# A change to a kernel

A Trainium2 kernel in raw Bass for eight cores. Each change is traced through the code before it is run; then its result is given, and at the end why.

## The inputs

From the reference program:

~~~python
D_MODEL = 2048
BATCH = 8
SEQ = 2048
DEPTH = 1
CHUNK = 64
SUB_CHUNK = 16
N_SUB = CHUNK // SUB_CHUNK
A_HEADS = 8
A_HEAD_DIM = 128
A_WIDTH = A_HEADS * A_HEAD_DIM
B_HEADS = 4
B_KEY_DIM = 128
B_VAL_DIM = 256
B_KEY_WIDTH = B_HEADS * B_KEY_DIM
B_VAL_WIDTH = B_HEADS * B_VAL_DIM
GK_RANK = 16
GATE_LOGIT_NORMALIZER = 16.0
IN_WIDTH = 4 * A_WIDTH + 2 * B_KEY_WIDTH + 2 * B_VAL_WIDTH + GK_RANK + 2 * D_MODEL
FFN_HIDDEN = -(-(8 * D_MODEL) // (3 * 256)) * 256
N_MOD = 6
EPS = 1e-6
kernel_name = "hgrn2_gla_parallel_hybrid_adaln"
def setup_inputs(seed: int = 0) -> dict:
    key = jax.random.key(seed)
    ks = jax.random.split(key, 20)
    D, L = D_MODEL, DEPTH
    def nrm(k, shape, s):
        return jax.random.normal(k, shape, jnp.float32) * s
    return {
        "x": nrm(ks[0], (BATCH, SEQ, D), 1.0),
        "c": nrm(ks[1], (BATCH, D), 1.0),
        "w_ada": nrm(ks[2], (L, D, N_MOD * D), 0.5 * D ** -0.5),
        "b_ada": nrm(ks[3], (L, N_MOD * D), 0.01),
        "norm1_w": 1.0 + nrm(ks[4], (L, D), 0.02),
        "w_in": nrm(ks[5], (L, D, IN_WIDTH), D ** -0.5),
        "w_gk2": nrm(ks[6], (L, GK_RANK, B_KEY_WIDTH), GK_RANK ** -0.5),
        "b_gk2": nrm(ks[7], (L, B_KEY_WIDTH), 0.01),
        "lb_param": nrm(ks[8], (L + 1, A_WIDTH), 0.5),
        "a_norm_w": 1.0 + nrm(ks[9], (L, A_HEAD_DIM), 0.02),
        "b_norm_w": 1.0 + nrm(ks[10], (L, B_VAL_DIM), 0.02),
        "w_up_a": nrm(ks[11], (L, A_WIDTH, D), A_WIDTH ** -0.5),
        "w_up_b": nrm(ks[12], (L, B_VAL_WIDTH, D), B_VAL_WIDTH ** -0.5),
        "w_o": nrm(ks[13], (L, D, D), D ** -0.5),
        "norm2_w": 1.0 + nrm(ks[14], (L, D), 0.02),
        "w_ffn_in": nrm(ks[15], (L, D, 2 * FFN_HIDDEN), D ** -0.5),
        "w_ffn_out": nrm(ks[16], (L, FFN_HIDDEN, D), FFN_HIDDEN ** -0.5),
        "final_norm_w": 1.0 + nrm(ks[17], (D,), 0.02),
    }
~~~

## The kernel

This version passes the check below. Parts that the changes do not touch are left out, as marked.

~~~python
import numpy as np
import concourse.bass as bass
import concourse.mybir as mybir
from concourse.bass_utils import run_bass_kernel_spmd
from contextlib import ExitStack
F32 = mybir.dt.float32
BF16 = mybir.dt.bfloat16
AF = mybir.ActivationFunctionType
ALU = mybir.AluOpType
D = 2048
T = 2048
ST = 1024
# ... lines 13 to 19 stand in the diff
SM_N2 = 112
SM_NF = 128
SM_LB0 = 144
SM_LB1 = 152
SM_ANW = 160
SM_BNW = 161
SM_BGK = 163
SM_C = 167
SM_LO = 183
NSM = 184
WOF = 16 * KB
HT = 44 * KB
MG = 76 * KB
Y = 108 * KB
Z = 140 * KB
class Count:
    def __init__(self, sem):
        self.sem, self.n, self.value = sem, 0, {}
    def up(self, *key):
        self.n += 1
        self.value[key] = self.n
        return self.sem, 1
    def landed(self, *key):
        self.n += 16
        self.value[key] = self.n
        return self.sem, 16
class Still:
    def matmul(self, *a, **k):
        return self
    transpose = activation = tensor_tensor = tensor_scalar = scalar_tensor_tensor = matmul
    tensor_copy = tensor_tensor_scan = memset = dma_start = then_inc = matmul
class Engine:
    def __init__(self, e):
        self.e, self.met = e or Still(), {}
        self.counting = e is None
    def wait_ge(self, count, *key):
        if self.counting:
            return
        v = count.value[key]
        if self.met.get(count, 0) < v:
            self.e.wait_ge(count.sem, v)
            self.met[count] = v
class Banks:
    def __init__(self, K):
        self.K, self.free = K, {}
    def take(self, pe, b, key, *free):
        if b in self.free:
            pe.wait_ge(*self.free[b])
        self.free[b] = free
        self.K.bank[key] = b
        return self.K.ps[b]
    def hold(self, b, *free):
        self.free[b] = free
class Plan:
    pass
def half(t, hf):
    return t[:, hf * 512:hf * 512 + 512]
def col(t, i):
    return t[:, i:i + 1]
def blocks(t, c):
    return t.rearrange("p (n t) -> p n t", t=c)
def mac(pe, p, pairs, first=True, last=True, again=False):
    ins = None
    for i, (w, r) in enumerate(pairs):
        ins = pe.e.matmul(p, w, r, start=first and i == 0, stop=last and i == len(pairs) - 1, skip_group_check=again)
    return ins
def chunk(w, k):
    return w[:, k * 128:k * 128 + 128]
def plan(nc, es):
    K = Plan()
    def din(name, shape):
        return nc.dram_tensor(name, list(shape), F32, kind="ExternalInput").ap()
    K.xT = din("xT", [16, 128, T])
    K.smalls_d = din("smalls", [128, NSM])
    K.c_d = din("c_row", [1, D])
    K.wgk2_d = din("wgk2", [128, 512])
    K.wgkl_d = din("wgkl", [128, 512])
    K.cst_d = din("cst", [128, 384])
    K.w_adc_d = din("w_ada_c", [32, 128, 2048])
    K.w_ada_d = din("w_ada_l", [64, 128, 2048])
    K.w_in_d = din("w_in_l", [56, 128, 2048])
    K.w_m_d = din("w_m_l", [16, 128, 4096])
    K.w_v_d = din("w_v_l", [16, 128, 2048])
    K.w_upa_d = din("w_upa_l", [16, 128, 1024])
    K.w_upb_d = din("w_upb_l", [16, 128, 1024])
    K.w_o_d = din("w_o_l", [8, 128, 2048])
    K.w_op_d = din("w_op_l", [4, 128, 4096])
    K.w_fi_d = din("w_fi_l", [44, 128, 4096])
    K.w_fp_d = din("w_fp_l", [3, 8, 128, 3072])
    K.w_fo_d = din("w_fo_l", [16, 128, 1024])
    K.outT = nc.dram_tensor("outT", [16, 128, T], F32, kind="ExternalOutput").ap()
    SB = es.enter_context(nc.sbuf_tensor("SB", [128, 207 * KB // 4], F32))
    PS = [es.enter_context(nc.psum_tensor(f"PS{i}", [128, 512], F32)) for i in range(8)]
    K.ps = [p[:, :] for p in PS]
    K.psb = [p[:, :].bitcast(BF16) for p in PS]
# ... lines 115 to 118 left out
    K.sb = sb
    at = [0]
# ... lines 121 to 124 left out
    K.cst = const(384, BF16)
    K.ident, K.m64, K.m128 = K.cst[:, 0:128], K.cst[:, 128:256], K.cst[:, 256:384]
    K.cm64, K.cm128 = const(512, BF16), const(512, BF16)
    K.onesA, K.onesB, K.onesD = const(128, BF16), const(128, BF16), const(128, F32)
    K.smalls = const(NSM, F32)
    at[0] = (at[0] + 511) // 512 * 512
    K.pers = [const(128, F32) for _ in range(8)] + [const(256, F32) for _ in range(4)]
    K.modr, K.mod = const(96, F32), const(96, F32)
    K.a1, K.a2, K.gt1h, K.bsc1 = [const(16, F32) for _ in range(4)]
    K.alpha, K.beta, K.nbeta, K.lbt = [const(8, F32) for _ in range(4)]
    K.nbgk = const(4, F32)
    K.ebl = [const(16, F32) for _ in range(3)]
    assert at[0] <= 15 * KB, at[0]
    K.slot = [sb(WOF + i * 4096, 2048, BF16) for i in range(6)]
    K.pair = [sb(WOF + i * 8192, 4096, BF16) for i in range(3)]
    K.hT = [sb(HT + 2 * KB * k, 1024, BF16) for k in range(16)]
    K.mg = [sb(MG + 2 * KB * k, 1024, BF16) for k in range(16)]
    K.yT = [sb(Y + 2 * KB * k, 1024, BF16) for k in range(16)]
    K.xres = [sb(Z + 4 * KB * k if k < 8 else Y + 4 * KB * (k - 8), 1024, F32) for k in range(16)]
    K.cond = sb(40 * KB, 2048, BF16)
    K.c_row = sb(MG + 24 * KB, 2048, F32, parts=1)
    K.onesr = sb(206 * KB, 128, F32, parts=1)
    K.ccol = sb(MG + 20 * KB, 16, BF16)
    K.adar = [sb(172 * KB + 4 * KB * i, 2048, BF16) for i in range(8)]
    K.xall = [sb(Y + 4 * KB * k, 1024, F32) for k in range(16)]
    K.rs0 = sb(MG, 1024, F32)
    K.q0 = [sb(MG + 4 * KB + 4 * KB * i, 1024, F32) for i in range(4)]
    K.eighth = [sb(WOF + 8 * KB + 2 * KB * i, 1024, BF16) for i in range(8)]
    K.part = {}
    for i, c in enumerate(EARLY):
        K.part[c] = sb((MG + 18 * KB + 4 * KB * i) if 0 < i < 3 else Y + 4 * KB * max(0, i - 2), 1024, F32)
    K.th = [sb(MG + 2 * KB * i, 512, F32) for i in range(2)]
    K.b = [sb(MG + 4 * KB + 2 * KB * i, 512, F32) for i in range(2)]
    K.eb = [sb(MG + 8 * KB + 2 * KB * i, 512, F32) for i in range(3)]
    K.enb = [sb(MG + 14 * KB + 2 * KB * i, 512, F32) for i in range(2)]
    K.sq = [sb(MG + 18 * KB + 2 * KB * i, 512, F32) for i in range(2)]
    K.wgk2 = sb(MG + 22 * KB, 512, F32)
    K.wgkl = sb(MG + 24 * KB, 512, BF16)
    K.wg = [sb(MG + 25 * KB, 512, BF16), sb(MG + 26 * KB, 512, BF16)]
    K.gkl = [sb(MG + 27 * KB, 512, BF16), sb(MG + 28 * KB, 512, BF16)]
    K.gkh = sb(MG + 29 * KB, 512, BF16)
    K.adax = [sb(MG + 22 * KB, 2048, BF16), sb(MG + 18 * KB, 2048, BF16)]
    K.yt = [sb(192 * KB, 512, F32), sb(MG + 30 * KB, 512, F32)]
    K.v = [sb(194 * KB, 4096, BF16), sb(Z + 10 * KB, 4096, BF16)]
    K.B0 = [sb(172 * KB + 2 * KB * i, 1024, BF16) for i in range(3)]
    K.B2 = [sb(178 * KB + 2 * KB * i, 1024, BF16) for i in range(3)]
    K.B5 = [sb(Z + 2 * KB * i, 1024, BF16) for i in range(3)]
    K.B1 = [sb(202 * KB + 2 * KB * i, 1024, BF16) for i in range(2)]
    K.B4 = [sb(184 * KB + 2 * KB * i, 1024, BF16) for i in range(4)]
    K.S = [sb(Z + 18 * KB + 2 * KB * i, 512, F32) for i in range(3)]
    K.Sbf = [sb(Z + 24 * KB + KB * i, 512, BF16) for i in range(4)]
    K.B7 = [sb(Z + 28 * KB + KB * i, 512, BF16) for i in range(2)]
    K.B8 = [sb(Z + 30 * KB + KB * i, 512, BF16) for i in range(2)]
    K.rs = [sb(Z + 6 * KB + 2 * KB * i, 512, F32) for i in range(2)]
    K.tha = [sb(172 * KB + 2 * KB * i, 512, F32) for i in range(2)]
    K.thb = [sb(176 * KB + 2 * KB * i, 512, F32) for i in range(4)]
    K.pa = [sb(184 * KB + 2 * KB * i, 512, F32) for i in range(4)]
    K.pb = [sb(192 * KB + 2 * KB * i, 512, F32) for i in range(2)]
    K.ms = [sb(196 * KB + 2 * KB * i, 1024, BF16) for i in range(4)]
    K.upw = [sb(Z + (24 + 2 * n) * KB, 1024, BF16) for n in range(4)]
    K.mnew = [sb(Z + KB * i, 512, BF16) for i in range(24)]
    K.accD = sb(HT, 1024, F32)
    K.rsD = sb(190 * KB, 1024, F32)
    K.dq = [sb(HT + 8 * KB + 2 * KB * i, 512, F32) for i in range(3)]
    K.dt = [sb(182 * KB + 2 * KB * i, 512, F32) for i in range(4)]
    K.os = [sb(194 * KB + 2 * KB * i, 1024, BF16) for i in range(4)]
    K.ot = [sb(o * KB, 512, F32) for o in (188, 190, 192, 74)]
    K.onew = [[sb(o + KB * i, 512, BF16) for i in range(8)] for o in (HT + 14 * KB, HT + 22 * KB, 172 * KB, 180 * KB)]
    K.wextra = [sb(o, 2048, BF16) for o in (202 * KB, HT + 4 * KB)]
    K.actT = [sb(172 * KB + 2 * KB * j, 1024, BF16) for j in range(12)]
    K.ft = [sb(196 * KB + 2 * KB * i, 512, F32) for i in range(4)]
# ... lines 196 to 229 left out
def late(s, c):
    return s == 0 and c in EARLY
RIGHTS = (8, 48, 4, 40)
def head_steps(s, positions=False):
# ... lines 234 to 269 left out
    def front_a(i):
# ... lines 271 to 286 left out
        for hf in range(2):
            event(at + 10 + 3 * hf, 'scan', n, hf)
            event(at + 23 + 2 * hf, 'b0', n, hf)
            event(at + 28 + 2 * hf, 'k1', n, hf)
            event(max(at + 32, pos[0]) + 5 + hf, 'b2', n, hf)
        block('g', n, 24 + i, 'sg')
    def front_b(i):
# ... lines 294 to 302 left out
        for hf in range(2):
            event(at + 26 + 8 * hf, 'bk', n, hf, 36 + i)
            event(at + 36 + 8 * hf, 'k1', n, hf)
        block('q', n, 32 + i, 'bq')
        block('g', n, 48 + 2 * i, 'sg')
        block('g2', n, 49 + 2 * i, 'sg2')
    vstart = 0
    for i in range(8):
        n = 12 * s + i
        if not (s == 0 and i == 1):
            front_a(i)
        if s == 0 and i == 0:
            front_a(1)
        if i % 4 == 0:
            vstart = values(4 * s + i // 4)
            base = max(base, vstart + 104)
        else:
            base = max(base, pos[0])
        tail(n, A, 12)
        base += 96
    piece(('gkl', s, 0), 4)
    event(pos[0], 'gc', s, 0)
    piece(('gkl', s, 1), 4)
    event(pos[0], 'gc', s, 1)
    for i in range(4):
        n = 12 * s + 8 + i
        if i % 2 == 0:
            vstart = values(4 * s + 2 + i // 2)
            base = max(base, vstart + 80)
        front_b(i)
        base = max(base, pos[0])
        tail(n, LAST_B, 16)
        base += 128
    if s == 0:
        for at in HEAD_ADAS:
            event(at, 'ada', 0)
    else:
        for i, x in enumerate(FINAL):
            event(20 + 5 * i if i < 16 else 10 * i - 60, 'final', *x)
    for i in range(4):
        event(base - 8 + RIGHTS[0] * i, 'rights', s, i)
        event(base + RIGHTS[1] + RIGHTS[2] * i, 'rights2', s, i)
    event(base + RIGHTS[3], 'mw', s)
    for fc in range(2):
        for row in range(2):
            for hf in range(2):
                piece(('m', s, fc, row, hf, 0), 8)
                piece(('m', s, fc, row, hf, 1), 8)
                event(pos[0], 'mt', s, fc, row, hf)
        for hf in range(2):
            piece(('ua', s, fc, hf), 8)
            event(pos[0], 'pa', s, fc, hf)
    for hf in range(2):
        piece(('ub', s, 0, hf), 8)
        event(pos[0], 'pb', s, 0, hf)
    out.sort()
    return [(pos, step) if positions else step for pos, _, _, step in out]
def side(n):
    return n % 12 < 8
def geometry(n):
    return (64, 128, 1, 8, 4) if side(n) else (128, 256, 2, 4, 2)
def vplace(n):
    s, i = divmod(n, 12)
    return (4 * s + i // 4, (i % 4) * 128) if i < 8 else (4 * s + 2 + (i - 8) // 2, (i % 2) * 256)
def state(K, n, c):
    gs, dv = geometry(n)[4], geometry(n)[1]
    return K.S[(4 * n + c // gs) % 3][:, (c % gs) * dv:(c % gs) * dv + dv]
def sbf(K, n, c):
    gs, dv = geometry(n)[4], geometry(n)[1]
# ... lines 372 to 377 stand in the diff
    for j in range(4):
        p = banks.take(pe, 4 + j, ('cond', j), K.act, 'cond', j)
        pe.e.matmul(p, K.onesr, K.c_row[:, j * 512:j * 512 + 512], start=True, stop=True).then_inc(*K.pe.up('cond', j))
    def modulation(n):
        w = K.adar[n % 8]
# ... lines 383 to 389 stand in the diff
            modulation(0)
        pe.wait_ge(K.act, 'square', k)
        for hf in range(2):
            if k == 0:
                pe.wait_ge(K.dve, 'ones')
                banks.take(pe, hf, ('norm', hf), K.act, 'rs0', hf)
            pe.e.matmul(K.ps[hf], K.onesD, half(K.q0[k % 4], hf), start=k == 0, stop=k == 15).then_inc(*K.pe.up('norm', k, hf))
    def first(kc):
        for j, c in enumerate((8, 0)):
            for hf in range(2):
                if kc == 0:
                    pe.wait_ge(K.d_slot[j], 'w', c)
                    banks.take(pe, 2 * j + hf, ('fq'[j], 0, hf), K.act, ('th', 'sq')[j], 0, hf)
                pe.wait_ge(K.act, 'hT', kc, hf)
                ins = pe.e.matmul(K.ps[2 * j + hf], chunk(K.slot[j], kc), half(K.hT[kc], hf), start=kc == 0, stop=kc == 15)
                if kc == 15:
                    ins.then_inc(*K.pe.up('fq'[j], 0, hf))
    done = [0]
# ... lines 408 to 419 stand in the diff
        if kc:
            modulation(2 * kc)
# ... lines 422 to 430 stand in the diff
        ring[0] += 1
        return banks.take(pe, (ring[0] - 1) % 4, key, *free)
    tails = [0]
    def take_tail(key, *free):
        tails[0] += 1
        return banks.take(pe, 4 + (tails[0] - 1) % 4, key, *free)
    freed_by = {'f': 'th', 'q': 'sq', 'g': 'sg', 'g2': 'sg2'}
    if s == 0:
        pe.wait_ge(K.d_const[2], 'cst')
    for step in head_steps(s):
        kind = step[0]
        if kind in ('f', 'q', 'g', 'g2', 'k'):
            _, n, hf, c, part = step
            w = K.slot[K.w['w', s, c]]
            if part == 0:
                pe.wait_ge(K.d_slot[K.w['w', s, c]], 'w', s, c)
                if s == 1:
                    pe.wait_ge(K.act, 'next', 15, hf)
                if kind == 'k' or kind == 'q' and not side(n):
                    p = take((kind, n, hf), K.dve, 'b' + kind, n, hf)
                else:
                    p = take((kind, n, hf), K.act, freed_by[kind], n, hf)
            p = K.ps[K.bank[kind, n, hf]]
            ins = mac(pe, p, [(chunk(w, k), half(K.hT[k], hf)) for k in range(8 * part, 8 * part + 8)], part == 0, part == 1)
            if part:
                ins.then_inc(*K.pe.up(kind, n, hf))
        elif kind == 'late':
            _, name, n, hf, c = step
            w = K.slot[K.w['w', s, c]]
            pe.wait_ge(K.d_slot[K.w['w', s, c]], 'w', s, c)
            p = take((name, n, hf), K.dve, 'late', name, n, hf)
            mac(pe, p, [(chunk(w, k - E2), half(K.hT[k], hf)) for k in range(E2, 16)]).then_inc(*K.pe.up(name, n, hf))
        elif kind == 'v':
            _, gi, tb, part = step
            if part == 0:
                take(('v', gi, tb), K.dve, 'v', gi, tb)
            p = K.ps[K.bank['v', gi, tb]]
            for i in (2 * part, 2 * part + 1):
                slot = K.w['v', gi, i]
                pe.wait_ge(K.d_slot[slot], 'v', gi, i)
                ins = mac(pe, p, [(K.hT[4 * i + j][:, tb * 128:tb * 128 + 128], K.slot[slot][:, j * 512:j * 512 + 512])
                                  for j in range(4)], i == 0, i == 3)
                if i == 3 or tb == 7:
                    ins.then_inc(*K.pe.up('v', gi, tb, i))
        elif kind == 'gkl':
            hf = step[2]
            pe.wait_ge(K.d_const[4], 'wgkl', s)
            p = take((kind, s, hf), K.dve, 'gkl', s, hf)
            for k in range(16):
                ins = pe.e.matmul(p[32 * (k % 4):32 * (k % 4) + 32, :], K.wgkl[:, k * 32:k * 32 + 32], half(K.hT[k], hf),
                                  start=k < 4, stop=k >= 12, tile_position=(0, 32 * (k % 4)))
            ins.then_inc(*K.pe.up(kind, s, hf))
        elif kind == 'gp':
            _, n, hf = step
            i = n % 12 - 8
            p = take((kind, n, hf), K.act, 'gl', n, hf)
            pe.wait_ge(K.dve, 'gkl', s, hf)
            mac(pe, p, [(chunk(w, i), K.gkl[hf]) for w in K.wg]).then_inc(*K.pe.up(kind, n, hf))
        elif kind == 'T':
            n = step[1]
            take_tail((kind, n), K.act, 'B5', n)
            p = K.psb[K.bank[kind, n]]
            pe.wait_ge(K.dve, 'k1', n, 1)
            for b in range(8):
                ins = pe.e.transpose(chunk(p, b), chunk(K.B1[n % 2], b), K.ident)
            ins.then_inc(*K.pe.up(kind, n))
        elif kind == 'sc':
            _, n, hf = step
            p = take_tail((kind, n, hf), K.dve, 'B7', n, hf)
            pe.wait_ge(K.dve, 'b2', n, hf)
            for j in range(4):
                b = 4 * hf + j
                ins = pe.e.matmul(chunk(p, j), chunk(K.B0[n % 3], b), chunk(K.B2[n % 3], b), start=True, stop=True)
# ... lines 504 to 517 left out
        elif kind == 'o':
# ... lines 519 to 522 left out
            for ec in range(ne):
                p = take_tail((kind, n, hf, ec), K.dve, 'y', n, hf)
                pe.wait_ge(K.dve, 'state', n, hf)
                for j in range(4):
                    b = 4 * hf + j
                    pe.e.matmul(chunk(p, j), v[:, b * 512 + vcol + ec * 128:b * 512 + vcol + ec * 128 + 128],
                                chunk(K.B7[hf], j), start=True, stop=False)
                    for cc in range(128 // C):
                        c = (128 // C) * b + cc
                        ins = pe.e.matmul(p[:, j * 128 + cc * C:j * 128 + cc * C + C], chunk(sbf(K, n, c), ec),
# ... lines 533 to 535 left out
        elif kind == 'nm':
# ... lines 537 to 540 left out
            mac(pe, p, [(K.onesA if ne == 1 else K.onesB, K.B8[hf if ne == 1 else ec]) for ec in range(ne)]
# ... lines 542 to 551 left out
        if step in NORM3:
            hf = NORM3.index(step)
            tensor_norm(K, pe, banks, 6 + hf, K.acc3, hf, ('norm3', 0, hf), (K.dve, 'addo', 0, 15, hf, 'sum'),
                        (K.act, 'rs3', 0, hf))
def plain(K, pe, wp, row, acts, hf, p, part, key, made=None):
    hk = len(acts) // 2
    blk = ((3, 1), (2, 0))[row]
    if made:
        for i, k in enumerate(H2_ORDER[8 * part:8 * part + 8]):
            made(k)
            ins = mac(pe, p, [(chunk(wp, blk[k % 2] * hk + k // 2), half(acts[k], hf))], part == 0 and i == 0, part == 1 and i == 7)
        ins.then_inc(*K.pe.up(*key, *((part,) if part == 0 else ())))
        return
    for g in (2 * part, 2 * part + 1):
        mac(pe, p, [(chunk(wp, blk[k % 2] * hk + k // 2), half(acts[k], hf)) for k in range(4 * g, 4 * g + 4)],
            g == 0, g == 3).then_inc(*K.pe.up(*key, *((g,) if g < 3 else ())))
def tensor_up(K, pe, take, s, kind, fc, hf):
# ... lines 569 to 578 left out
    mac(pe, p, [(chunk(w, k), half(y[k], hf)) for k in range(8)]).then_inc(*K.pe.up(kind, s, fc, hf))
def seven(K, pe, wp, hk, rights, sums, take, key, empty, between=(None, None, None)):
# ... lines 581 to 583 left out
    def part(p, w, r, first, again):
        return mac(pe, p, [(chunk(w, k), r[k]) for k in range(hk)], first, True, again)
    a, b = [take((key, x), *empty[x]) for x in 'ab']
    part(a, a11, rights['11'], True, False).then_inc(*K.pe.up(key, 'a1'))
# ... lines 588 to 635 left out
def tensor_merge(K, pe, banks, s):
# ... lines 637 to 639 left out
    def take(key, *free):
        ring[0] += 1
        return banks.take(pe, order[(ring[0] - 1) % 16], key, *free)
# ... lines 643 to 646 left out
        def up(kind, c):
            for hf in range(2):
                tensor_up(K, pe, take, s, kind, c, hf)
# ... lines 650 to 655 left out
def six(pe, banks, start=0):
    ring = [start]
    def take(key, *free):
        ring[0] += 1
        return banks.take(pe, (ring[0] - 1) % 6, key, *free)
    return take
def tensor_norm(K, pe, banks, b, acc, hf, key, made, empty):
    p = banks.take(pe, b, key, *empty)
    pe.wait_ge(*made)
    pe.e.matmul(p, K.onesD, half(acc, hf), start=True, stop=True).then_inc(*K.pe.up(*key))
def tensor_proj(K, pe, banks, s):
    take = six(pe, banks)
    rights = proj_rights(K, s)
    def block(fc, hf, w, *landed, between=None):
        pe.wait_ge(*landed)
        p = take(('proj', s, fc, hf), K.dve, 'addx', s, fc, hf)
        pairs = [(chunk(w, k), half(K.mg[k], hf)) for k in range(16)]
        pe.wait_ge(K.dve, 'mg', s, 14, hf)
        mac(pe, p, pairs[:8], True, False)
        if between:
            between()
        mac(pe, p, pairs[8:15], False, False)
        pe.wait_ge(K.dve, 'mg', s, 15, hf)
        mac(pe, p, pairs[15:], False, True).then_inc(*K.pe.up('proj', s, fc, hf))
# ... lines 680 to 692 left out
    def norm():
        tensor_norm(K, pe, banks, 6, K.accD, 0, ('normD', s, 0), (K.dve, 'addx', s, 15, 0, 'sum'), (K.act, 'rsD', s, 0))
# ... lines 695 to 704 left out
def tensor_ffn(K, pe, banks, s):
    take = six(pe, banks)
# ... lines 707 to 709 left out
    for hf in range(2):
        def made(k):
            pe.wait_ge(K.act, 'h2', s, k, hf)
        for j in range(3):
# ... lines 714 to 718 left out
            if hf == 0 and j == 0:
                tensor_norm(K, pe, banks, 7, K.accD, 1, ('normD', s, 1), (K.dve, 'addx', s, 15, 1, 'sum'), (K.act, 'rsD', s, 1))
    last = None
    for q in range(4):
        rights = ffn_rights(K, s, q)
        for j in range(3 if q == 0 else 0, 12 if q < 3 else 8):
# ... lines 725 to 730 left out
            if s == 0 and q == 3 and j in (1, 2):
                tensor_norm(K, pe, banks, 5 + j, K.nrs, j - 1, ('normN', j - 1), (K.dve, 'nsq', 59 + 2 * j), (K.act, 'nrs', j - 1))
# ... lines 733 to 736 left out
    if s == 0:
        def out(fc, hf, w, *landed):
# ... lines 739 to 741 left out
            mac(pe, p, [(chunk(w, k), half(K.actT[k], hf)) for k in range(7)], True, False)
# ... lines 743 to 745 left out
            mac(pe, p, [(chunk(w, 7), half(K.actT[7], hf))], False, True).then_inc(*K.pe.up('out', s, fc, hf))
# ... lines 747 to 757 left out
    else:
        for n, (c0, width) in enumerate(LAST):
            for fc in range(16):
# ... lines 761 to 766 left out
                mac(pe, p, [(chunk(K.wq[fc], k), K.actT[k][:, c0:c0 + width]) for k in range(7)], True, False)
# ... lines 768 to 770 left out
                mac(pe, p, [(chunk(K.wq[fc], 7), K.actT[7][:, c0:c0 + width])], False, True).then_inc(*K.pe.up('last', fc, n))
                if n == 1 and fc == 1:
                    tensor_final0(K, pe, banks)
                if n and fc >= 2:
                    tensor_squares(K, pe, banks, n, fc - 2)
            if n:
                for fc in (14, 15):
                    tensor_squares(K, pe, banks, n, fc)
LAST = ((0, 512), (512, 256), (768, 128), (896, 128))
def tensor_final0(K, pe, banks):
    p = banks.take(pe, 6, ('norm3', 1, 0), K.act, 'rs3', 1, 0)
# ... lines 782 to 785 left out
def tensor_squares(K, pe, banks, n, fc):
    b, width = (0, 7, 6, 7)[n], LAST[n][1]
    if fc == 0:
        banks.take(pe, b, ('ends', n), K.act, 'rs3', 1, n)
# ... lines 790 to 792 left out
def tensor_out_pair(K, pe, take, s, q, i, r, before):
# ... lines 794 to 799 left out
    def part(p, w, right, first, again):
        return mac(pe, p, [(chunk(w, k), right[k]) for k in range(6)], first, True, again)
    a, b, c = take((key, 'a'), K.dve, key, 'x11'), take((key, 'b'), K.dve, key, 'x21'), take((key, 'c'), K.dve, key, 'x12')
    pe.wait_ge(K.dve, 'act', s, q, 10, 0)
    part(a, a11, r['11'], True, False).then_inc(*K.pe.up(key, 'a1'))
# ... lines 805 to 826 left out
def tensor(K, pe):
    banks = Banks(K)
    tensor_start(K, pe, banks)
    for s in range(NST):
        tensor_heads(K, pe, banks, s)
        tensor_merge(K, pe, banks, s)
        tensor_proj(K, pe, banks, s)
        tensor_ffn(K, pe, banks, s)
# ... lines 835 to 838 left out
def scalar_start(K, act):
    act.wait_ge(K.d_const[0], 'smalls')
    act.e.activation(out=K.ccol, in_=K.smalls[:, SM_C:SM_C + 16], func=AF.Silu).then_inc(*K.act.up('ccol'))
# ... lines 842 to 854 left out
    for kc in range(16):
        for hf in range(2):
            act.wait_ge(K.dve, 'xn', kc, hf)
            act.e.activation(out=half(K.hT[kc], hf), in_=half(K.xall[kc], hf), func=AF.Identity, bias=col(K.mod, kc),
                             scale=col(K.a1, kc)).then_inc(*K.act.up('hT', kc, hf))
# ... lines 860 to 870 left out
def scalar_heads(K, act, s):
# ... lines 872 to 878 left out
    for step in head_steps(s):
# ... lines 880 to 889 left out
        elif kind == 'ln':
            i = n % 12
            for hf in range(2):
                act.wait_ge(K.act, 'th', n, hf)
                act.wait_ge(K.dve, 'alpha')
                act.e.activation(out=K.b[hf], in_=K.th[hf], func=AF.Ln, bias=col(K.alpha, i),
                                 scale=col(K.beta, i)).then_inc(*K.act.up('b', n, hf))
        elif kind == 'gl':
            i = n % 12 - 8
            for hf in range(2):
                act.wait_ge(K.pe, 'gp', n, hf)
                act.e.activation(out=K.b[hf], in_=K.ps[K.bank['gp', n, hf]], func=AF.Exp, bias=col(K.nbgk, i),
# ... lines 902 to 976 left out
def scalar_seven(K, act, key, t, *reused):
    act.wait_ge(K.pe, key, 'a1')
# ... lines 979 to 1034 left out
def scalar_h2(K, act, s, fc, hf):
    act.wait_ge(K.dve, 'h2', s, fc, hf)
    act.wait_ge(K.dve, 'mod', 48 + fc)
    act.e.activation(out=half(K.mg[fc], hf), in_=K.dt[H2_ORDER.index(fc) % 4], func=AF.Identity, bias=col(K.mod, 48 + fc),
                     scale=col(K.a2, fc)).then_inc(*K.act.up('h2', s, fc, hf))
# ... lines 1040 to 1054 left out
def scalar_ffn(K, act, s):
# ... lines 1056 to 1070 left out
    for key in ffn_jobs(s):
        name, _, q, j = key
        if name == 'out':
            act.wait_ge(K.pe, key, 'a1')
# ... lines 1075 to 1078 left out
        def next_square(i):
# ... lines 1080 to 1086 left out
            if k == 0:
                act.wait_ge(K.dve, 'mod', 95)
# ... lines 1089 to 1100 left out
    if s == 0:
# ... lines 1102 to 1108 left out
        def hidden(k):
            for hf in range(2):
                act.wait_ge(K.dve, 'nh', k, hf)
                act.wait_ge(K.pe, ('ffn', 0, 3, 7), 'b4')
                act.e.activation(out=half(K.hT[k], hf), in_=half(K.nh[k % 5], hf), func=AF.Identity, bias=col(K.mod, k),
                                 scale=col(K.a1, k)).then_inc(*K.act.up('next', k, hf))
        hidden(0)
        hidden(1)
        for fc in range(10):
            for hf in range(2):
                square(fc, hf)
            hidden(fc + 2)
        for fc in range(6):
            square(10 + fc, 0)
            if fc < 4:
                hidden(12 + fc)
        for fc in range(6):
            square(10 + fc, 1)
    else:
        for n, (c0, width) in enumerate(LAST):
            for fc in range(16):
                x = K.xres[fc][:, c0:c0 + width]
                act.wait_ge(K.dve, 'addl', fc, n)
                if n == 0:
                    if fc >= 6:
                        act.wait_ge(K.dve, 'acc', fc - 4)
                    out = half((K.acc3, K.acc4)[fc], 0) if fc < 2 else K.ft[fc % 4]
                else:
                    if 16 * n + fc - 4 >= 16:
                        act.wait_ge(K.pe, 'lsq', (fc - 4) % 16, n - (fc < 4))
                    else:
                        act.wait_ge(K.dve, 'acc', 12 + fc)
                    out = K.ft[(16 * n + fc) % 4][:, 0:width]
                act.e.activation(out=out, in_=x, func=AF.Square).then_inc(*K.act.up('lsq', fc, n))
                act.wait_ge(K.act, 'lsq', fc, n)
                act.e.activation(out=x, in_=x, func=AF.Copy, scale=col(K.smalls, SM_NF + fc)).then_inc(*K.act.up('scaled', fc, n))
                if n == 1 and fc == 2:
                    act.wait_ge(K.pe, 'norm3', 1, 0)
                    table_ln_exp(act, K, half(K.rs3, 0), K.ps[6], ('rs3', 1, 0))
            if n:
                act.wait_ge(K.pe, 'lsq', 15, n)
                table_ln_exp(act, K, K.rs3[:, c0:c0 + width], K.ps[K.bank['ends', n]][:, 0:width], ('rs3', 1, n))
OUT = [(fc, hf) for fc in range(10) for hf in range(2)] + [(10 + i, hf) for hf in range(2) for i in range(6)]
def scalar(K, act):
    scalar_start(K, act)
    for s in range(NST):
        scalar_heads(K, act, s)
        scalar_merge(K, act, s)
        scalar_proj(K, act, s)
        scalar_ffn(K, act, s)
def vector_start(K, dve):
    dve.e.memset(K.onesr, 1.0).then_inc(*K.dve.up('onesr'))
    dve.e.memset(K.onesD, 1.0 / D).then_inc(*K.dve.up('ones'))
    dve.wait_ge(K.d_const[0], 'smalls')
    sm = K.smalls
    dve.e.tensor_tensor(out=K.lbt, in0=sm[:, SM_LB0:SM_LB0 + 8], in1=sm[:, SM_LB1:SM_LB1 + 8],
                        op=ALU.subtract).then_inc(*K.dve.up('lbt'))
    dve.e.tensor_scalar(out=K.nbgk, in0=sm[:, SM_BGK:SM_BGK + 4], scalar1=-1.0, scalar2=None, op0=ALU.mult, op1=ALU.bypass)
    dve.e.tensor_scalar(out=K.bsc1, in0=sm[:, SM_BADA + 16:SM_BADA + 32], scalar1=1.0, scalar2=None, op0=ALU.add,
                        op1=ALU.bypass).then_inc(*K.dve.up('bsc1'))
    dve.e.memset(K.onesA, 1.0 / 128)
    dve.e.memset(K.onesB, 1.0 / 256)
    for t in K.pers:
        ins = dve.e.memset(t, 0.0)
    for t, c in ((K.cm64, 64), (K.cm128, 128)):
        dve.e.memset(t, 1.0).then_inc(*K.dve.up('mask', c))
        dve.wait_ge(K.dve, 'mask', c)
        dve.e.memset(blocks(t, c)[:, :, 0:1], 0.0).then_inc(*K.dve.up('mask made', c))
    dve.wait_ge(K.act, 'lbt')
    for t, m, a in ((K.alpha, 0.25, 0.75), (K.beta, -0.25, 0.25), (K.nbeta, 0.25, -0.25)):
        dve.e.tensor_scalar(out=t, in0=K.lbt, scalar1=m, scalar2=a, op0=ALU.mult, op1=ALU.add).then_inc(*K.dve.up('alpha'))
    done = [0]
    def early(count):
# ... lines 1182 to 1191 stand in the diff
            done[0] += 1
# ... lines 1193 to 1199 stand in the diff
            x = half(K.xall[kc], hf)
            if hf == 1:
                dve.wait_ge(K.pe, 'adc', 2 * kc + 1)
                dve.e.tensor_tensor(out=col(K.mod, kc), in0=K.ps[7][:, 0:1], in1=col(sm, SM_BADA + kc),
                                    op=ALU.add).then_inc(*K.dve.up('adc', 2 * kc + 1))
            ins = dve.e.tensor_tensor(out=x, in0=x, in1=half(K.rs0, hf), op=ALU.mult)
# ... lines 1206 to 1213 stand in the diff
        dve.wait_ge(K.act, 'cond', 3)
    dve.e.scalar_tensor_tensor(out=w, in0=w, scalar=1.0, in1=K.cond, op0=ALU.mult, op1=ALU.mult,
                               accum_out=col(K.modr, m)).then_inc(*K.dve.up('modr', m))
    dve.wait_ge(K.dve, 'modr', m)
    dve.e.tensor_tensor(out=col(K.mod, m), in0=col(K.modr, m), in1=col(K.smalls, SM_BADA + m),
                        op=ALU.add).then_inc(*K.dve.up('mod col', m))
    if m // 16 == 2:
        dve.wait_ge(K.dve, 'mod col', m)
        dve.e.tensor_scalar(out=col(K.gt1h, m - 32), in0=col(K.mod, m), scalar1=0.5, scalar2=None, op0=ALU.mult,
                            op1=ALU.bypass).then_inc(*K.dve.up('mod', m))
    elif m // 16 == 4:
        dve.wait_ge(K.dve, 'mod col', m)
        dve.e.tensor_scalar(out=col(K.a2, m - 64), in0=col(K.mod, m), scalar1=1.0, scalar2=col(K.smalls, SM_N2 + m - 64),
                            op0=ALU.add, op1=ALU.mult).then_inc(*K.dve.up('mod', m))
    else:
        K.dve.value['mod', m] = K.dve.n
HEAD_ADAS = (330, 418, 439, 514, 535, 610, 631, 706, 727, 802, 823, 898, 919, 946, 994, 1042, 1090, 1138, 1186, 1234, 1282, 1330, 1378, 1426, 1474)
HEAD_B = 715
AGKL = 32 + max(i for i, at in enumerate(HEAD_ADAS) if i % 2 and at < HEAD_B)
ADA = list(range(32, 48)) + list(range(64, 80)) + list(range(48, 64)) + list(range(80, 96))
def vector_heads(K, dve, s):
    last = 12 * s + 11
    adas = [0]
    def decayed(n, hf, C):
        nb = 512 // C
        b0, b1, eb = half(K.B0[n % 3], hf), half(K.B1[n % 2], hf), eb_tile(K, n, hf)
        end = blocks(eb, C)[:, :, C - 1:C]
        dve.wait_ge(K.dve, 'B0', n, hf)
        dve.wait_ge(K.act, 'eb', n, hf)
        if n % 12 > 1:
            dve.wait_ge(K.pe, 'T', n - 2)
        dve.e.tensor_tensor(out=blocks(b1, C), in0=blocks(b0, C), in1=end.broadcast_to([128, nb, C]),
                            op=ALU.mult).then_inc(*K.dve.up('k1', n, hf))
        dve.e.tensor_copy(out=K.ebl[n % 3][:, hf * nb:hf * nb + nb].rearrange("p (n o) -> p n o", o=1),
                          in_=end).then_inc(*K.dve.up('ebl', n, hf))
    for step in head_steps(s):
        kind, n = step[0], step[1]
        if kind == 'ladd':
            _, name, n, hf, c = step
            part = half(K.part[c], hf)
            dve.wait_ge(K.pe, name, n, hf)
            dve.e.tensor_tensor(out=part, in0=K.ps[K.bank[name, n, hf]], in1=part, op=ALU.add).then_inc(*K.dve.up('late', name, n, hf))
        elif kind == 'scan':
            _, n, hf = step
            dve.wait_ge(K.act, 'b', n, hf)
            dve.e.tensor_tensor_scan(out=K.b[hf], data0=K.cm64 if side(n) else K.cm128, data1=K.b[hf], initial=0.0,
                                     op0=ALU.mult, op1=ALU.add).then_inc(*K.dve.up('scan', n, hf))
        elif kind == 'b0':
            _, n, hf = step
            dve.wait_ge(K.act, 'enb', n, hf)
            if n % 12 > 2:
                dve.wait_ge(K.pe, 'sc', n - 3, 1)
            dve.e.scalar_tensor_tensor(out=half(K.B0[n % 3], hf), in0=K.th[hf], scalar=1.0, in1=K.enb[hf],
                                       op0=ALU.subtract, op1=ALU.mult).then_inc(*K.dve.up('B0', n, hf))
        elif kind == 'k1':
            decayed(n, step[2], geometry(n)[0])
        elif kind == 'b2':
            _, n, hf = step
            dve.wait_ge(K.act, 'sq', n, hf)
            dve.wait_ge(K.act, 'eb', n, hf)
            if n % 12 > 2:
                dve.wait_ge(K.pe, 'o', n - 3, 1, geometry(n - 3)[2] - 1)
            dve.e.scalar_tensor_tensor(out=half(K.B2[n % 3], hf), in0=K.sq[hf], scalar=col(K.nbeta, n % 12),
                                       in1=eb_tile(K, n, hf), op0=ALU.mult, op1=ALU.mult).then_inc(*K.dve.up('b2', n, hf))
        elif kind == 'bk':
            _, n, hf, c = step
            if late(s, c):
                src = half(K.part[c], hf)
# ... lines 1282 to 1308 left out
        elif kind == 'gc':
# ... lines 1310 to 1321 left out
            dve.e.scalar_tensor_tensor(out=K.gkl[hf], in0=K.gkh, scalar=col(K.smalls, SM_LO), in1=p, op0=ALU.mult,
# ... lines 1323 to 1342 left out
        elif kind == 'st':
            _, n, c = step
            C, dv, ne, nch, gs = geometry(n)
            hf, k = divmod(c, nch)
# ... lines 1347 to 1354 left out
            dve.e.scalar_tensor_tensor(out=to, in0=state(K, n, c), scalar=col(K.ebl[n % 3], c), in1=kv, op0=ALU.mult,
# ... lines 1356 to 1358 left out
        elif kind == 'yt':
# ... lines 1360 to 1362 left out
            for ec in range(ne):
# ... lines 1364 to 1368 left out
                dve.e.scalar_tensor_tensor(out=yt, in0=K.ps[K.bank['o', n, hf, ec]], scalar=col(K.smalls, nw),
# ... lines 1370 to 1521 left out
def vector_proj(K, dve, s):
# ... lines 1523 to 1534 left out
    def add(fc, hf, src, *made):
# ... lines 1536 to 1538 left out
        dve.wait_ge(K.dve, 'mod', 32 + fc)
        dve.e.scalar_tensor_tensor(out=x, in0=src, scalar=col(K.gt1h, fc), in1=x, op0=ALU.mult,
# ... lines 1541 to 1626 left out
def vector_ffn(K, dve, s):
# ... lines 1628 to 1758 left out
    if s == 0:
        def add(fc, hf):
# ... lines 1761 to 1763 left out
            dve.e.scalar_tensor_tensor(out=x, in0=K.ps[K.bank['out', s, fc, hf]], scalar=col(K.mod, 80 + fc), in1=x,
# ... lines 1765 to 1796 left out
    else:
        def last_add(fc, n):
# ... lines 1799 to 1802 left out
            dve.e.scalar_tensor_tensor(out=x, in0=K.ps[K.bank['last', fc, n]][:, 0:width], scalar=col(K.mod, 80 + fc), in1=x,
# ... lines 1804 to 1836 left out
def final_scale(K, dve, fc, hf):
# ... lines 1838 to 1840 left out
    dve.e.scalar_tensor_tensor(out=x, in0=x, scalar=col(K.smalls, SM_NF + fc), in1=half(K.rs3, hf), op0=ALU.mult,
                               op1=ALU.mult).then_inc(*K.dve.up('final', 0, fc, hf))
def vector_out_pair(K, dve, s, q, i, weights):
    key = ('out', s, q, i)
    x11, x12, x21, x22 = [half(K.xres[2 * i + r], hf) for r in range(2) for hf in range(2)]
    g1, g2 = col(K.mod, 80 + 2 * i), col(K.mod, 81 + 2 * i)
# ... lines 1847 to 1850 left out
    dve.wait_ge(K.dve, 'mod', 95)
# ... lines 1852 to 1864 left out
        for k in range(6):
            right_op(K, dve, r['t4'][k], r['21'][k], r['t2'][k], ALU.subtract, 'ot4', s, q)
        dve.wait_ge(K.dve, key, 'x22')
        add(x22, b, g2, 'b3', 'x22 last')
        weights('s2')
    add(x11, a, g1, 'a2', 'x11')
    weights('s4')
    dve.wait_ge(K.dve, key, 'x12 first')
    add(x12, c, g1, 'd', 'x12')
    weights('a21')
    if i:
        dve.wait_ge(K.dve, key, 'x22')
        add(x22, b, g2, 'b3', 'x22 last')
    if i == 7:
        r = ffn_rights(K, s, q + 1)
        for k in range(8):
            right_op(K, dve, r['t3'][k], r['t2'][k], r['11'][k], ALU.subtract, 't3', 'ffn', s, q + 1)
        for k in range(2):
            right_op(K, dve, r['t4'][k], r['21'][k], r['t2'][k], ALU.subtract, 't4', 'ffn', s, q + 1)
    add(x21, b, g2, 'b4', 'x21')
    if i == 7:
        for k in range(2, 8):
            right_op(K, dve, r['t4'][k], r['21'][k], r['t2'][k], ALU.subtract, 't4', 'ffn', s, q + 1)
def vector(K, dve):
    vector_start(K, dve)
    for s in range(NST):
        vector_heads(K, dve, s)
        vector_merge(K, dve, s)
        vector_proj(K, dve, s)
        vector_ffn(K, dve, s)
def head_loads(s):
    first, end, out = {}, {}, []
    adas = [-1, 60]
    for pos, step in head_steps(s, True):
        if step[0] in ('f', 'q', 'g', 'g2', 'k'):
            key = ('w', s, step[3])
        elif step[0] == 'late':
            key = ('w', s, step[4])
        elif step[0] == 'v':
            key = ('v', step[1])
        elif step[0] == 'ada':
            adas.append(pos)
            continue
        else:
            continue
        first.setdefault(key, pos)
        end[key] = pos
    ring = [0, 1, 4, 2, 3] if s == 0 else [0, 1, 2, 3, 4, 5]
    last, m = {}, 0
    for key in first:
        for i in range(4 if key[0] == 'v' else 1):
            slot = ring[m % len(ring)]
            m += 1
            out.append((last.get(slot, -2 if s == 0 and m > 5 else -3), len(out), key + ((i,) if key[0] == 'v' else ()), slot))
            last[slot] = end[key]
    for i, at in enumerate(adas[:-2]):
        if i % 2 and HEAD_ADAS[i] > HEAD_B:
            at = max(at, 790)
        out.append((at + 25, len(out), ('ada', ADA[i]), i))
    out.append((100 if s else HEAD_ADAS[AGKL - 32] + 25, len(out), ('wgkl', s), None))
    p = 1 if s else 0
    out.append((max(last[2 * p], last[2 * p + 1]), len(out), ('m', s), None))
    out.sort()
    return out
def gpsimd_start(K, pool):
    def modulation(n):
        m = 16 * (1 - n % 2) + n // 2
        if n >= 8:
            pool.wait_ge(K.pe, 'adc', n - 8)
# ... lines 1934 to 1940 stand in the diff
                         ).then_inc(*K.d_eighth[m % 8].landed('early', m))
    modulation(0)
    for m in range(8):
        early(m)
    pool.wait_ge(K.d_x[8], 0)
    modulation(1)
    pool.wait_ge(K.d_x[11], 0)
    modulation(2)
    pool.wait_ge(K.d_x[13], 0)
# ... lines 1950 to 1969 stand in the diff
    K.free[slot] = free
    K.w[key] = slot
def fill_pair(K, pool, place, src, key, free, cols=4096):
    pool.wait_ge(*K.free[2 * place])
    pool.wait_ge(*K.free[2 * place + 1])
    pool.e.dma_start(out=K.pair[place][:, 0:cols], in_=src).then_inc(*K.d_slot[2 * place].landed(*key))
    K.free[2 * place] = K.free[2 * place + 1] = free
    K.w[key] = place
def block_end(s, c):
    if c < 32:
        return 'qfxg'[c // 8], 12 * s + c % 8, 1
    if c < 40:
        return 'qk'[(c - 32) // 4], 12 * s + 8 + c % 4, 1
    return ('g', 'g2')[c % 2], 12 * s + 8 + (c - 48) // 2, 1
def gpsimd_heads(K, pool, s):
    last = 12 * s + 11
    for _, _, key, slot in head_loads(s):
        if key[0] == 'w':
            c = key[2]
            if late(s, c):
                fill(K, pool, slot, K.slot[slot][:, 0:2048 - E2 * 128], K.w_in_d[c, :, E2 * 128:2048], key, (K.pe, *block_end(s, c)))
            else:
                fill(K, pool, slot, K.slot[slot], K.w_in_d[c], key, (K.pe, *block_end(s, c)))
        elif key[0] == 'v':
            fill(K, pool, slot, K.slot[slot], K.w_v_d[key[1] % 4 * 4 + key[2]], key, (K.pe, 'v', key[1], 7, key[2]))
        elif key[0] == 'ada':
            m, late_b = key[1], HEAD_ADAS[slot] > HEAD_B
            if slot % 2 == 0:
                fill(K, pool, 5, K.slot[5], K.w_ada_d[m - 32], key, (K.dve, 'modr', m))
                continue
            if slot > 1 and HEAD_ADAS[slot - 2] > HEAD_B:
                pool.wait_ge(K.dve, 'modr', ADA[slot - 2])
            elif late_b:
                pool.wait_ge(K.dve, 'b2', 7, 1)
            elif slot > 1:
                pool.wait_ge(K.dve, 'modr', ADA[slot - 2])
            else:
                pool.wait_ge(K.act, 'th', 1, 1)
                pool.wait_ge(K.act, 'sq', 1, 1)
            pool.e.dma_start(out=K.adax[late_b], in_=K.w_ada_d[m - 32]).then_inc(*K.d_adax[late_b].landed(*key))
        elif key[0] == 'm':
            fill_pair(K, pool, 1 if s else 0, K.w_m_d[0], ('m', s, 0), (K.pe, 'm', s, 0, 1, 1))
        else:
            if s == 0:
                pool.wait_ge(K.dve, 'modr', AGKL)
            else:
                pool.wait_ge(K.pe, 'norm3', 0, 1)
            pool.e.dma_start(out=K.wgkl, in_=K.wgkl_d[:, :]).then_inc(*K.d_const[4].landed('wgkl', s))
    for fc in range(2):
        slot = (4 if s else 2) + fc
        fill(K, pool, slot, K.slot[slot][:, 0:1024], K.w_upa_d[fc], ('ua', s, fc), (K.pe, 'ua', s, fc, 1))
        K.w['ua', s, fc] = ('slot', slot)
    fill_pair(K, pool, 0 if s else 2, K.w_m_d[1], ('m', s, 1), (K.pe, 'm', s, 1, 1, 1))
    fill_merge(K, pool, s, 2)
    K.upfree = {0: (K.pe, 'o', last, 1, 1), 1: (K.pe, 'o', last, 1, 1), 2: (K.pe, 'o', last, 1, 1), 3: (K.pe, 'nm', last, 1)}
    for fc in range(2):
        fill_up(K, pool, s, 'ub', fc)
def fill_up(K, pool, s, kind, fc):
    n = fc % 2 + (2 if kind == 'ub' else 0)
    pool.wait_ge(*K.upfree[n])
    src = K.w_upa_d if kind == 'ua' else K.w_upb_d
    pool.e.dma_start(out=K.upw[n], in_=src[fc]).then_inc(*K.d_up[n].landed(kind, s, fc))
    K.upfree[n] = (K.pe, kind, s, fc, 1)
    K.w[kind, s, fc] = ('up', n)
def fill_merge(K, pool, s, fc):
    place = 2 * (fc % 2) if s == 0 else (fc - 1) % 3
    fill_pair(K, pool, place, K.w_m_d[fc], ('m', s, fc), (K.pe, ('merge', s, fc), 'b4'))
def gpsimd_merge(K, pool, s):
    def ada(i):
# ... lines 2039 to 2238 left out
def prep_inputs(x, c, w_ada, b_ada, norm1_w, w_in, w_gk2, b_gk2, lb_param, a_norm_w, b_norm_w,
# ... lines 2240 to 2269 left out
    sm = np.zeros((128, NSM), np.float32)
    sm[:, SM_BADA:SM_BADA + 96] = _pcol(f(b_ada)[0])
    sm[:, SM_N1:SM_N1 + 16] = _pcol(f(norm1_w)[0])
    sm[:, SM_N2:SM_N2 + 16] = _pcol(f(norm2_w)[0])
    sm[:, SM_NF:SM_NF + 16] = _pcol(f(final_norm_w))
    sm[:, SM_LB0:SM_LB0 + 8] = _pcol(f(lb_param)[0])
    sm[:, SM_LB1:SM_LB1 + 8] = _pcol(f(lb_param)[1])
    sm[:, SM_ANW:SM_ANW + 1] = _pcol(f(a_norm_w)[0])
    sm[:, SM_BNW:SM_BNW + 2] = _pcol(f(b_norm_w)[0])
    sm[:, SM_BGK:SM_BGK + 4] = _pcol(f(b_gk2)[0])
    sm[:, SM_LO] = -((np.arange(128) // 16) % 2)
    sms = []
    for b in range(8):
        sms.append(sm.copy())
# ... lines 2284 to 2303 left out
~~~

## The check

Each version is built for the chip and then run in the instruction-level simulator with its race detector on. The run must end, and the outputs must be finite and agree with the reference within bounds. A version can fail by a data race, a semaphore race, a deadlock, NaN or inf, wrong values, a read of memory that it has not written, or a refusal by the build. The simulator fills memory that was never written with NaN and refuses most reads of bytes that still belong to an earlier tile.

## Change 1, to the kernel above

~~~diff
--- before.py
+++ after.py
@@ -13,7 +13,8 @@
 NST = T // ST
 EPS = 1e-6
 KB = 1024
-E1, E2 = 8, 13
+E = 0, 4, 9, 13
+E2 = E[3]
 EARLY = (24, 9, 1, 10, 2, 11, 36, 37, 38, 39)
 SM_BADA = 0
 SM_N1 = 96
@@ -372,6 +373,8 @@
     return K.Sbf[c // gs][:, (c % gs) * dv:(c % gs) * dv + dv]
 NORM3 = ('f', 12, 0, 8, 1), ('f', 12, 1, 8, 1)
 FINAL = [(fc, hf) for fc in (0, 1, 2, 7, 6, 4, 5, 3, *range(8, 16)) for hf in range(2)]
+def early_count(kc):
+    return 0 if kc < 4 else 4
 def tensor_start(K, pe, banks):
     pe.wait_ge(K.d_const[1], 'c_row')
     pe.wait_ge(K.dve, 'onesr')
@@ -383,7 +386,7 @@
         pe.wait_ge(K.d_ada[n % 8], n)
         if n == 0:
             pe.wait_ge(K.act, 'ccol')
-        p = banks.take(pe, 7, ('adc', n), K.dve, 'adc', n)
+        p = banks.take(pe, 6 + n % 2, ('adc', n), K.dve, 'adc', n)
         mac(pe, p[:, 0:1], [(chunk(w, k), col(K.ccol, k)) for k in range(16)]).then_inc(*K.pe.up('adc', n))
     for k in range(16):
         if k == 2:
@@ -408,12 +411,11 @@
     def early(count):
         for _ in range(count):
             m, hf = divmod(done[0], 2)
-            stage, i = divmod(m, 10)
-            k0, k1 = ((0, E1), (E1, E2))[stage]
+            k0, k1 = E[m // 10:m // 10 + 2]
             w = K.eighth[m % 8]
             pe.wait_ge(K.d_eighth[m % 8], 'early', m)
             pe.wait_ge(K.act, 'hT', k1 - 1, hf)
-            p = banks.take(pe, 4 + done[0] % 3, ('early', m, hf), K.dve, 'early', m, hf)
+            p = banks.take(pe, 4 + done[0] % 2, ('early', m, hf), K.dve, 'early', m, hf)
             mac(pe, p, [(chunk(w, k - k0), half(K.hT[k], hf)) for k in range(k0, k1)]).then_inc(*K.pe.up('early', m, hf))
             done[0] += 1
     for kc in range(16):
@@ -422,9 +424,9 @@
         modulation(2 * kc + 1)
         if kc:
             first(kc - 1)
-        early(0 if kc < 8 else 2 if kc == 8 else 3)
+        early(early_count(kc))
     first(15)
-    early(40 - done[0])
+    early(60 - done[0])
 def tensor_heads(K, pe, banks, s):
     ring = [0]
     def take(key, *free):
@@ -1182,10 +1184,10 @@
         for _ in range(count):
             m, hf = divmod(done[0], 2)
             stage, i = divmod(m, 10)
-            part, p = half(K.part[EARLY[i]], hf), K.ps[4 + done[0] % 3]
+            part, p = half(K.part[EARLY[i]], hf), K.ps[4 + done[0] % 2]
             dve.wait_ge(K.pe, 'early', m, hf)
             if stage:
-                dve.wait_ge(K.dve, 'early', i, hf)
+                dve.wait_ge(K.dve, 'early', m - 10, hf)
                 dve.e.tensor_tensor(out=part, in0=p, in1=part, op=ALU.add).then_inc(*K.dve.up('early', m, hf))
             else:
                 dve.e.tensor_copy(out=part, in_=p).then_inc(*K.dve.up('early', m, hf))
@@ -1193,7 +1195,7 @@
     dve.wait_ge(K.dve, 'bsc1')
     for kc in range(16):
         dve.wait_ge(K.pe, 'adc', 2 * kc)
-        dve.e.tensor_scalar(out=col(K.a1, kc), in0=K.ps[7][:, 0:1], scalar1=col(K.bsc1, kc), scalar2=col(sm, SM_N1 + kc),
+        dve.e.tensor_scalar(out=col(K.a1, kc), in0=K.ps[6][:, 0:1], scalar1=col(K.bsc1, kc), scalar2=col(sm, SM_N1 + kc),
                             op0=ALU.add, op1=ALU.mult).then_inc(*K.dve.up('adc', 2 * kc))
         for hf in range(2):
             dve.wait_ge(K.act, 'rs0', hf)
@@ -1206,8 +1208,8 @@
             ins.then_inc(*K.dve.up('xn made', kc, hf))
         for hf in range(2):
             K.dve.value['xn', kc, hf] = K.dve.n
-        early(0 if kc < 8 else 2 if kc == 8 else 3)
-    early(40 - done[0])
+        early(early_count(kc))
+    early(60 - done[0])
 def modulate(K, dve, m, w, *landed):
     dve.wait_ge(*landed)
     if m == 32:
@@ -1934,7 +1936,7 @@
         pool.e.dma_start(out=K.adar[n % 8], in_=K.w_adc_d[m]).then_inc(*K.d_ada[n % 8].landed(n))
     def early(m):
         stage, i = divmod(m, 10)
-        k0, k1 = ((0, E1), (E1, E2))[stage]
+        k0, k1 = E[stage:stage + 2]
         if m >= 8:
             pool.wait_ge(K.pe, 'early', m - 8, 1)
         pool.e.dma_start(out=K.eighth[m % 8][:, 0:(k1 - k0) * 128], in_=K.w_in_d[EARLY[i], :, k0 * 128:k1 * 128]
@@ -1950,20 +1952,20 @@
     pool.e.dma_start(out=K.slot[0], in_=K.w_in_d[8]).then_inc(*K.d_slot[0].landed('w', 8))
     modulation(3)
     pool.e.dma_start(out=K.slot[1], in_=K.w_in_d[0]).then_inc(*K.d_slot[1].landed('w', 0))
-    for n in range(4, 24):
+    for n in range(4, 16):
         modulation(n)
     at = 8
-    for n in range(24, 32, 2):
-        for m in {24: (8,), 26: (9,), 28: (10, 11), 30: (12,)}[n]:
+    for n in range(16, 32, 2):
+        modulation(n)
+        for m in range(at, at + 2):
             early(m)
-            at = m + 1
-        modulation(n)
+        at += 2
         modulation(n + 1)
     pool.e.dma_start(out=K.cst, in_=K.cst_d[:, :]).then_inc(*K.d_const[2].landed('cst'))
-    for m in range(at, 20):
+    for m in range(at, 30):
         early(m)
-    K.free = {0: (K.pe, 'f', 0, 1), 1: (K.pe, 'q', 0, 1), 2: (K.pe, 'early', 17, 1), 3: (K.pe, 'early', 19, 1),
-              4: (K.pe, 'early', 13, 1), 5: (K.pe, 'early', 15, 1)}
+    K.free = {0: (K.pe, 'f', 0, 1), 1: (K.pe, 'q', 0, 1), 2: (K.pe, 'early', 25, 1), 3: (K.pe, 'early', 27, 1),
+              4: (K.pe, 'early', 29, 1), 5: (K.pe, 'early', 23, 1)}
 def fill(K, pool, slot, t, src, key, free):
     pool.wait_ge(*K.free[slot])
     pool.e.dma_start(out=t, in_=src).then_inc(*K.d_slot[slot].landed(*key))
~~~

### Trace

1. The hunks in order.
 - Constants: `E1, E2 = 8, 13` becomes `E = 0, 4, 9, 13`, with `E2 = E[3]` = 13.
 - New `early_count(kc)`: 0 below kc 4, else 4.
 - PE `modulation`: bank 7 becomes bank `6 + n % 2`.
 - PE `early`: k ranges come from E; bank `4 + done[0] % 3` becomes `4 + done[0] % 2`.
 - PE loop: new counts, total 60 instead of 40.
 - Vector `early`: the same bank change, and the wait becomes `'early', m - 10`. `a1` reads `K.ps[6]`. The loop counts change.
 - Pool: k ranges, the interleave of `modulation` and `early` loads, m up to 29, and new `K.free` entries for slots 2 to 5.

2. Stage indices. m runs 0..29. `E[m // 10:m // 10 + 2]` gives (0,4), (4,9), (9,13), always two values. Vector's stage 0 copies and stages 1 and 2 add, so k 0..12 is covered once. The `late` step still covers `range(E2, 16)`, that is 13..15, and its load still starts at `E2 * 128`. Column widths are 512, 640 and 512, within the 1024 columns of an `eighth`. The sum is complete.

3. Counts. kc 4..15 gives 12 × 4 = 48, and `early(60 - done[0])` adds 12. PE and Vector use the same function, so both walk the same (m, hf). At kc=4: m 0,1; kc=8: m 8,9; kc=9: m 10,11; kc=15: m 22,23; afterwards m 24..29.

4. Bank agreement. done = 2m + hf, so `done % 2` is hf on both engines: bank 4 for hf 0, bank 5 for hf 1. For adc, n=2kc uses bank 6, which Vector reads as `K.ps[6][:, 0:1]`; n=2kc+1 uses bank 7, and the `col(K.mod, kc)` line still reads `K.ps[7]`. Modulation(0) takes bank 6 after `'cond', 2` and modulation(1) takes bank 7 after `'cond', 3`. Banks 4 and 5 were left by cond 0 and 1. `first` uses 0..3. Can PE write a bank while Vector reads it? `take` waits for `'early', m-1, hf` or `'adc', n-2`, each incremented by the reading instruction. The head's tail banks 4..7 inherit those same free entries.

5. The accumulator tiles. `K.part` for i=0 lies at Y, i=3 at Y+4 KB, up to i=9 at Y+28 KB, while `K.xall[k]` lies at Y + 4 KB·k. So part 0 covers xall 0, part 3 covers xall 1, and part 9 covers xall 7. Formerly stage 0 waited for hT 7; now `pe.wait_ge(K.act, 'hT', k1 - 1, hf)` waits only for hT 3. Does Vector's `tensor_copy` overwrite an xall that is still to be scaled, or that ScalarE has yet to read?
 - m=0 at kc=4 hits xall 0; m=3 at kc=5 hits xall 1; both are below 4.
 - m=4,5 at kc=6 hit xall 2,3.
 - m=6,7 at kc=7 hit xall 4,5. The explicit wait for hT 3 does not cover these.
 - m=8,9 at kc=8 hit xall 6,7.

6. Step 5 needs the PE order. Before `early(early_count(kc))` the loop runs `first(kc - 1)`, which executes `pe.wait_ge(K.act, 'hT', kc, hf)` for both halves. At kc=7 PE has met hT 6 before the early matmuls for m=6,7; at kc=8 it has met hT 7 before m=8,9. Vector copies only after `dve.wait_ge(K.pe, 'early', m, hf)`, attached to that matmul. The Trainium skill's PSUM page says matmuls start and complete in program order, and that engine-attached increments fire on completion. ScalarE's hT read of xall k therefore precedes the copy, with at least one tile to spare.

7. Parts 1 and 2 lie at MG+22 KB to MG+30 KB and meet `c_row` (MG+24 KB to 32 KB). Its readers are the four cond matmuls, ahead of everything else on PE, so the same chain covers m=1 and 2 at kc=4 and 5. `ccol` sits at MG+20 KB, outside, as do `q0` (to MG+20 KB) and `rs0`.

8. Read after write on Vector: stage 1 waits for `m - 10`, the copy; stage 2 waits for `m - 10`, the stage 1 add into the same part. The old wait on `i` would not have named it; this one does. Before `ladd` reads the result, PE's take for m=29 waited for Vector's m=28, and Vector waited for PE's m=29, so only m=29 itself lacks a closing wait inside this phase. It belongs to column block 39, the last key block, used at the end of the head; many later Vector waits on its own count (`'B0'` in `decayed`) precede it.

9. Could Pool, PE and Vector wait in a ring? Pool issues modulation 0..15 and early 0..7 first. Modulation(16) waits for adc 8 (PE kc=4), early(8) and early(9) for PE early 0 and 1 (kc=4), and modulation(17) for adc 9. PE kc=4 needs ada loads 8 and 9, slots 0 and 1 and eighths 0 and 1, all issued before. In the middle, n=22 loads m 14,15 and waits for adc 14 and early 6,7, PE kc=7; PE first needs those at kc=11. At the end, n=30 loads m 22,23 and waits for early 14,15 and adc 22,23, PE kc=11, while the need is at kc=15. Loads 24..29 wait for early 16..21, from kc=12..14. Pool's group j waits on PE iteration j−4 throughout, so no ring forms there.

10. PE against Vector. At kc=9, m 10 needs hT 8, hence `'xn', 8`, which Vector posts before its early calls of kc=8; those wait for PE early 8 and 9, issued in PE's kc=8. At kc=14, m 20 needs hT 12, likewise already met. After `first(15)`, hT 15 exists because Vector issued xn 15 before its own early calls. PE modulation(2kc+1) now needs only adc 2kc−1. No cycle here either.

11. Slot release. `eighth` i sits at WOF+8 KB+2 KB·i, so slot 2 holds eighths 0,1; slot 3 holds 2,3; slot 4 holds 4,5; slot 5 holds 6,7. The last users are m 24,25; 26,27; 28,29; 22,23. `K.free` names 25, 27, 29, 23 with hf 1, each the later of its pair. Each `d_eighth` semaphore has one DMA in flight, since load m waits for PE early m−8, which itself waited for load m−8. A partial count cannot satisfy a wait.

12. Remaining unseen lines could still name `E1`, but no printed line does. The riskiest new access is the stage 0 copy over xall 4..7, closed by the hT waits inside `first(kc - 1)`. No fault appears, so the forecast is that the version passes.

Verdict before the run: it passes the check (chance of passing: 88 in 100).

### Result

The version passed the check. It also gave the right result on a Trainium2 chip.

## Why change 1 passed

A near version failed with a data race:

~~~text
PsumBankConflict: PSUM bank conflict (core 0): PE WRITE(PS7) and the earlier DVE READ(PS7) both use PSUM bank 7, partitions 0-31, and nothing orders them: the earlier instruction is DVE instruction #27 and engine PE is only synchronized with DVE instructions through #3.
[cut]
~~~

From that version to this one:

~~~diff
--- before.py
+++ after.py
@@ -387,9 +387,6 @@
         if n == 0:
             pe.wait_ge(K.act, 'ccol')
-        if n > 1:
-            pe.wait_ge(K.dve, 'adc', n - 2)
-        p = K.ps[7]
-        banks.hold(7, K.dve, 'adc', n)
-        mac(pe, p[:, n % 2:n % 2 + 1], [(chunk(w, k), col(K.ccol, k)) for k in range(16)]).then_inc(*K.pe.up('adc', n))
+        p = banks.take(pe, 6 + n % 2, ('adc', n), K.dve, 'adc', n)
+        mac(pe, p[:, 0:1], [(chunk(w, k), col(K.ccol, k)) for k in range(16)]).then_inc(*K.pe.up('adc', n))
     for k in range(16):
         if k == 2:
@@ -419,5 +416,5 @@
             pe.wait_ge(K.d_eighth[m % 8], 'early', m)
             pe.wait_ge(K.act, 'hT', k1 - 1, hf)
-            p = banks.take(pe, 4 + done[0] % 3, ('early', m, hf), K.dve, 'early', m, hf)
+            p = banks.take(pe, 4 + done[0] % 2, ('early', m, hf), K.dve, 'early', m, hf)
             mac(pe, p, [(chunk(w, k - k0), half(K.hT[k], hf)) for k in range(k0, k1)]).then_inc(*K.pe.up('early', m, hf))
             done[0] += 1
@@ -1188,5 +1185,5 @@
             m, hf = divmod(done[0], 2)
             stage, i = divmod(m, 10)
-            part, p = half(K.part[EARLY[i]], hf), K.ps[4 + done[0] % 3]
+            part, p = half(K.part[EARLY[i]], hf), K.ps[4 + done[0] % 2]
             dve.wait_ge(K.pe, 'early', m, hf)
             if stage:
@@ -1199,5 +1196,5 @@
     for kc in range(16):
         dve.wait_ge(K.pe, 'adc', 2 * kc)
-        dve.e.tensor_scalar(out=col(K.a1, kc), in0=K.ps[7][:, 0:1], scalar1=col(K.bsc1, kc), scalar2=col(sm, SM_N1 + kc),
+        dve.e.tensor_scalar(out=col(K.a1, kc), in0=K.ps[6][:, 0:1], scalar1=col(K.bsc1, kc), scalar2=col(sm, SM_N1 + kc),
                             op0=ALU.add, op1=ALU.mult).then_inc(*K.dve.up('adc', 2 * kc))
         for hf in range(2):
@@ -1206,5 +1203,5 @@
             if hf == 1:
                 dve.wait_ge(K.pe, 'adc', 2 * kc + 1)
-                dve.e.tensor_tensor(out=col(K.mod, kc), in0=K.ps[7][:, 1:2], in1=col(sm, SM_BADA + kc),
+                dve.e.tensor_tensor(out=col(K.mod, kc), in0=K.ps[7][:, 0:1], in1=col(sm, SM_BADA + kc),
                                     op=ALU.add).then_inc(*K.dve.up('adc', 2 * kc + 1))
             ins = dve.e.tensor_tensor(out=x, in0=x, in1=half(K.rs0, hf), op=ALU.mult)
~~~

The riskiest place is PSUM around the modulation matmuls. The old kernel used bank 7 for every n, and `banks.take` made each matmul wait for Vector's read of n-1. The change removes that serialization, so two results may be in flight.

It holds because `banks.take(pe, 6 + n % 2, ...)` gives neighbours different banks: from n=2 on, write n waits for Vector's read of `'adc', n - 2`, the previous user of that bank (n=0 and n=1 wait for `'cond', 2` and `'cond', 3`). Bank 6 is free for this because early matmuls now use `4 + done[0] % 2`, banks 4 and 5, on PE and Vector alike; `a1` reads `K.ps[6]` and `K.mod` reads `K.ps[7]`.

The near version put both results in bank 7, columns `n % 2`, waiting only for `n - 2` and only when `n > 1`. The message names the bank and engines but not the source lines. Counted from 1 in `vector_start`, waits aside, Vector instruction #27 is the `tensor_scalar` reading adc 0 and #3 is the `lbt` subtraction; the write is therefore the n=1 matmul, since n=2 and later wait for adc 0 or a later read. The rule, from the message and the Trainium skill's PSUM page, is that different engines conflict per bank and quadrant, disjoint columns included. The near version on the chip: not run.

The trace in hindsight. Step 4 decided it: separate banks 6 and 7, and `take` waits for "`'adc', n-2`", incremented by the reading instruction. Step 12 ranks the xall copy as riskiest instead; the near run shows the bank split was the place to break.

Step 6 is false in "with at least one tile to spare". At kc=8, `first(7)` waits for hT 7, and m=9 then overwrites xall 7, so the margin is zero; at kc=7 the margin is one (hT 6 against xall 5). The order still holds.

Step 12 leaves open that unseen lines might name `E1`; the passing build and run settle that. Steps 7 and 8 rest partly on left-out lines for other users of those tiles.

To carry over. When a change lets one PSUM result be written while the previous one is still being read by another engine, check that they use different banks (or quadrants), not just different columns, and that the wait covers the last read of that same bank.
